# A change to a kernel

A Trainium2 kernel in Tile. Each change is traced through the code before it is run; then its result is given, and at the end why.

## The inputs

From the reference program:

~~~python
D_MODEL = 2048
BATCH = 1
SEQ = 256
DEPTH = 2
N_MIXERS = 2
HEAD_DIM = 128
EPS = 1e-6
FOX_HEADS = D_MODEL // HEAD_DIM
FOX_BLOCK = 128
DIL_PATTERNS = ((128, 1), (512, 4), (2048, 16))
N_GROUPS = len(DIL_PATTERNS)
DIL_SPAN = 128
DIL_HEADS = D_MODEL // (2 * HEAD_DIM)
DIL_V_DIM = D_MODEL // DIL_HEADS
ALIBI_MAX_EXP = 8.0
D_FF = 4 * D_MODEL
N_FOX_LAYERS = (DEPTH + 1) // 2
N_DIL_LAYERS = DEPTH // 2
kernel_name = "fox_dilated_hybrid_trunk"
_drawn_inputs = setup_inputs
def setup_inputs(seed: int = 0) -> dict:
    key = jax.random.key(seed)
    ks = jax.random.split(key, 16)
    D = D_MODEL
    nrm = lambda k, shape, fan_in: jax.random.normal(k, shape, jnp.float32) * fan_in ** -0.5
    x = jax.random.normal(ks[0], (BATCH, SEQ, D), jnp.float32)
    fox_qkv = nrm(ks[1], (N_FOX_LAYERS, D, 3 * FOX_HEADS * HEAD_DIM), D)
    fox_fg = 0.1 * nrm(ks[2], (N_FOX_LAYERS, D, FOX_HEADS), D)
    fox_w_in = jnp.concatenate([fox_qkv, fox_fg], axis=-1)
    fox_b_f = 3.0 + 0.1 * jax.random.normal(ks[3], (N_FOX_LAYERS, FOX_HEADS), jnp.float32)
    fox_q_gain = 1.0 + 0.02 * jax.random.normal(ks[4], (N_FOX_LAYERS, HEAD_DIM), jnp.float32)
    fox_k_gain = 1.0 + 0.02 * jax.random.normal(ks[5], (N_FOX_LAYERS, HEAD_DIM), jnp.float32)
    fox_w_out = nrm(ks[6], (N_FOX_LAYERS, FOX_HEADS * HEAD_DIM, D), FOX_HEADS * HEAD_DIM)
    dil_cols = 2 * N_GROUPS * DIL_HEADS * HEAD_DIM + DIL_HEADS * DIL_V_DIM
    dil_w_in = nrm(ks[7], (N_DIL_LAYERS, D, dil_cols), D)
    dil_q_gain = 1.0 + 0.02 * jax.random.normal(ks[8], (N_DIL_LAYERS, N_GROUPS, HEAD_DIM), jnp.float32)
    dil_k_gain = 1.0 + 0.02 * jax.random.normal(ks[9], (N_DIL_LAYERS, N_GROUPS, HEAD_DIM), jnp.float32)
    dil_w_out = nrm(ks[10], (N_DIL_LAYERS, DIL_HEADS * DIL_V_DIM, D), DIL_HEADS * DIL_V_DIM)
    mix_norm_g = 1.0 + 0.02 * jax.random.normal(ks[11], (DEPTH, D), jnp.float32)
    mlp_norm_g = 1.0 + 0.02 * jax.random.normal(ks[12], (DEPTH, D), jnp.float32)
    mlp_w_up = nrm(ks[13], (DEPTH, D, D_FF), D)
    mlp_w_down = nrm(ks[14], (DEPTH, D_FF, D), D_FF)
    return {"x": x, "fox_w_in": fox_w_in, "fox_b_f": fox_b_f, "fox_q_gain": fox_q_gain,
            "fox_k_gain": fox_k_gain, "fox_w_out": fox_w_out, "dil_w_in": dil_w_in,
            "dil_q_gain": dil_q_gain, "dil_k_gain": dil_k_gain, "dil_w_out": dil_w_out,
            "mix_norm_g": mix_norm_g, "mlp_norm_g": mlp_norm_g,
            "mlp_w_up": mlp_w_up, "mlp_w_down": mlp_w_down}
def setup_inputs(seed=0):
    import zlib
    import numpy as np
    out = dict(_drawn_inputs(seed))
    spreads = {}
    factors = {'fox_b_f': 23.272,
     'fox_q_gain': 8.0,
     'fox_k_gain': 8.0,
     'dil_q_gain': 8.0,
     'dil_k_gain': 8.0,
     'mix_norm_g': 4.687}
    for name, (base, spread) in spreads.items():
        noise = np.random.default_rng([zlib.crc32(name.encode()), seed]).standard_normal(out[name].shape)
        drawn = base * np.exp(spread * noise) if base else spread * noise
        out[name] = __import__('jax').numpy.asarray(drawn.astype(out[name].dtype))
    for name, factor in factors.items():
        out[name] = (out[name] * factor).astype(out[name].dtype)
    return out
~~~

## The kernel

This version passes the check below.

~~~python
import math
from contextlib import ExitStack
import concourse.bass as bass
import concourse.tile as tile
from concourse import mybir
from concourse.masks import make_identity
from concourse._compat import with_exitstack
F32 = mybir.dt.float32
F32R = mybir.dt.float32r
I32 = mybir.dt.int32
AF = mybir.ActivationFunctionType
ALU = mybir.AluOpType
AX = mybir.AxisListType
PSUM = bass.MemoryType.PSUM
P = 128
D = 2048
S = 256
NT = S // P
NC = 512
NX = D // NC
KC = D // P
DFF = 4 * D
FH = 16
DH = 8
EPS = 1e-6
BIG = 1e30
SCALE = 128.0 ** -0.5
DILATION = (1, 4, 16)
SPAN = 128
N_SLOPES = 3 * DH
RAW_BUFS = 5
W_BUFS = 5
W_SUB = 2
RAW_SUB = 2
CUT = 12
S_BUFS = 5
class Jobs:
    def __init__(self):
        self.now = 0
        self.live = []
        self.done = set()
        self.running = False
    def spawn(self, gen):
        self.live.append([self.now, None, gen])
        if not self.running:
            self._run()
    def _run(self):
        self.running = True
        for job in list(self.live):
            while job[0] <= self.now and (job[1] is None or job[1] in self.done):
                try:
                    got = next(job[2])
                except StopIteration:
                    self.live.remove(job)
                    break
                if isinstance(got, int):
                    job[0], job[1] = self.now + got, None
                    if not got:
                        continue
                else:
                    job[1] = got
        self.running = False
    def tick(self):
        self.now += 1
        self._run()
    def need(self, key):
        tries = 0
        while key not in self.done:
            self.tick()
            tries += 1
            assert tries < 10000, key
@with_exitstack
def trunk(ctx: ExitStack, tc, x, fox_w_in, fox_b_f, fox_q_gain, fox_k_gain, fox_w_out, dil_w_in,
          dil_q_gain, dil_k_gain, dil_w_out, mix_norm_g, mlp_norm_g, mlp_w_up, mlp_w_down, out):
    nc = tc.nc
    jobs = Jobs()
    const = ctx.enter_context(tc.tile_pool(name="const", bufs=1))
    act = ctx.enter_context(tc.tile_pool(name="act", bufs=1))
    wpool = ctx.enter_context(tc.tile_pool(name="wpool", bufs=1))
    work = ctx.enter_context(tc.tile_pool(name="work", bufs=1))
    small = ctx.enter_context(tc.tile_pool(name="small", bufs=8))
    dram = ctx.enter_context(tc.tile_pool(name="dram", bufs=1, space=bass.MemoryType.DRAM))
    ps_acc = ctx.enter_context(tc.tile_pool(name="ps_acc", bufs=4, space=PSUM))
    ps_tp = ctx.enter_context(tc.tile_pool(name="ps_tp", bufs=2, space=PSUM))
    ps_sc = ctx.enter_context(tc.tile_pool(name="ps_sc", bufs=2, space=PSUM))
    warm = small.tile([P, 1], F32, tag="warm", name="warm", bufs=1)
    nc.gpsimd.memset(warm, 0.0)
    nc.scalar.activation(warm, warm, AF.Exp)
    ident = const.tile([P, P], F32, name="ident")
    make_identity(nc, ident)
    mhalf = const.tile([P, 8], F32, name="mhalf")
    nc.gpsimd.memset(mhalf, -0.5)
    spare = ps_sc.tile([P, P], F32, tag="sc", name="spare")
    def wake(times):
        for _ in range(times):
            nc.tensor.transpose(spare, ident, ident)
    wake(8)
    gain = const.tile([P, 4 * KC + 8], F32, name="gain")
    MLP_G, FOX_G, DIL_G = 2 * KC, 4 * KC, 4 * KC + 2
    def gain_rows(name, sources, queue=nc.sync):
        rows = work.tile([2 * KC, P], F32, tag="s", name=name, bufs=S_BUFS)
        at = 0
        for src in sources:
            queue.dma_start(rows[at:at + src.shape[0], :], src)
            at += src.shape[0]
        return rows[0:at, :]
    def gain_columns(name, rows, at):
        n = rows.shape[0]
        ps = ps_tp.tile([P, 512], F32, tag="tp", name=f"ps_{name}")
        nc.tensor.transpose(ps[:, :n], rows, ident[:n, :n])
        return nc.vector.tensor_copy(gain[:, at:at + n], ps[:, :n])
    per_chunk = "l (c p) -> (l c) p"
    mix_rows = gain_rows("g_mix", [mix_norm_g.rearrange(per_chunk, p=P)], nc.gpsimd)
    xt = [act.tile([P, NT, NC], F32, tag=f"x{n}", name=f"x{n}") for n in range(NX)]
    xv = x[0].rearrange("(t p) d -> p t d", p=P)
    bf = const.tile([P, FH], F32, name="bf")
    wfs = work.tile([P, KC, 2 * FH], F32R, tag="t1", name="wfs")
    tables = {}
    def distances():
        di = work.tile([P, 3 * P], I32, tag="s", name="di", bufs=S_BUFS)
        nc.gpsimd.iota(di[:, 0:P], pattern=[[-1, P]], base=0, channel_multiplier=1)
        nc.gpsimd.iota(di[:, P:3 * P], pattern=[[-1, 2 * P]], base=P, channel_multiplier=1)
        return di
    def more_constants():
        yield 9
        wf = work.tile([P, KC, FH], F32, tag="t2", name="wf")
        with behind(issued["load"]):
            nc.sync.dma_start(wf, fox_w_in[0][:, 3 * D:3 * D + FH].rearrange("(c p) n -> p c n", p=P))
            nc.sync.dma_start(bf, fox_b_f.to_broadcast([P, FH]))
            qk_rows = gain_rows("g_qk", [fox_q_gain, fox_k_gain, dil_q_gain[0], dil_k_gain[0]])
            mlp_rows = gain_rows("g_mlp", [mlp_norm_g.rearrange(per_chunk, p=P)])
        di = distances()
        yield 6
        with behind(*issued["n0"]):
            nc.scalar.copy(wfs[:, :, 0:FH], wf)
            nc.vector.tensor_sub(wfs[:, :, FH:2 * FH], wf, wfs[:, :, 0:FH].bitcast(F32))
        jobs.done.add("wf")
        yield 1
        gain_columns("g_qk", qk_rows, FOX_G)
        for c in (FOX_G, DIL_G, DIL_G + 1, DIL_G + 2):
            nc.vector.tensor_scalar_mul(gain[:, c:c + 1], gain[:, c:c + 1], SCALE)
        yield 1
        gain_columns("g_mlp", mlp_rows, MLP_G)
        yield 1
        mask = work.tile([P, 3 * P], F32, tag="t0", name="mask")
        nc.vector.tensor_copy(mask, di)
        nc.vector.tensor_scalar(mask, mask, 0.0, None, ALU.is_ge)
        nc.vector.tensor_scalar(mask, mask, BIG, -BIG, ALU.mult, ALU.add)
        tables["mask"] = mask
        jobs.done.add("mask")
    def dilation_tables():
        di = distances()
        yield 2
        df = work.tile([P, 3 * P], F32, tag="s", name="df", bufs=S_BUFS)
        nc.vector.tensor_copy(df, di)
        for g, r in enumerate(DILATION):
            t = work.tile([P, 3 * P], F32, tag=f"t{g}", name=f"dist{g}")
            ok = work.tile([P, 3 * P], F32, tag="s", name=f"ok{g}", bufs=S_BUFS)
            nc.vector.tensor_scalar(ok, df, 0.0, None, ALU.is_ge)
            nc.vector.tensor_scalar(t, df, float(SPAN * r), None, ALU.is_le)
            nc.vector.tensor_mul(ok, ok, t)
            yield 1
            if r > 1:
                ri = work.tile([P, 3 * P], I32, tag="s", name=f"ri{g}", bufs=S_BUFS)
                nc.vector.tensor_scalar(ri, di, r - 1, None, ALU.bitwise_and)
                nc.vector.tensor_copy(t, ri)
                nc.vector.tensor_scalar(t, t, 0.0, None, ALU.is_equal)
                nc.vector.tensor_mul(ok, ok, t)
                yield 1
            nc.vector.tensor_mul(t, df, ok)
            nc.vector.tensor_scalar(ok, ok, -BIG, BIG, ALU.mult, ALU.add)
            nc.vector.tensor_add(t, t, ok)
            tables[g] = t
            jobs.done.add(("table", g))
            yield 1
    plan = []
    def add(w, rows, cols):
        for r in range(rows[0], rows[1], RAW_SUB * P):
            plan.append((w, r, cols))
    def add_pair(*chunks):
        for rows in ((0, CUT * P), (CUT * P, D)):
            for w, cols in chunks:
                add(w, rows, cols)
    def add_out(w):
        add_pair(*((w, [(n * NC, NC)]) for n in range(2)))
        for n in range(2, NX):
            add(w, (0, D), [(n * NC, NC)])
    for j in range(4):
        for part in range(3):
            add(fox_w_in[0], (0, D), [(part * D + j * NC, NC)])
    add_out(fox_w_out[0])
    def add_mlp(l):
        for b in range(4):
            if b == 0:
                add_pair(*((mlp_w_up[l], [(n * NC, NC)]) for n in range(2)))
            for n in range(0 if b else 2, 4):
                add(mlp_w_up[l], (0, D), [(b * D + n * NC, NC)])
            for n in range(NX):
                add(mlp_w_down[l], (b * D, (b + 1) * D), [(n * NC, NC)])
    add_mlp(0)
    for q4 in range(4):
        heads = [[(c, 2 * P), (3 * DH * P + c, 2 * P)] for c in (g * DH * P + q4 * 2 * P for g in range(3))]
        value = [(6 * DH * P + q4 * NC, NC)]
        if q4 == 0:
            add_pair((dil_w_in[0], value), (dil_w_in[0], heads[0]))
        for cols in heads[1:] if q4 == 0 else heads + [value]:
            add(dil_w_in[0], (0, D), cols)
    add_out(dil_w_out[0])
    add_mlp(1)
    issued = {}
    def behind(*instructions):
        stack = ExitStack()
        for i in instructions:
            stack.enter_context(tc.issue_after(getattr(i, "ins", i)))
        return stack
    def move(dst, src):
        with behind(issued["load"]):
            return nc.sync.dma_start(dst, src)
    def hold(first):
        if "held" not in issued:
            return ExitStack()
        with behind(issued["gained"]):
            nc.vector.memset(first, 0.0)
        return behind(*([issued["load"]] if issued["held"] == [] else []))
    state = {"raw": 0, "split": 0}
    raws, splits = [], []
    def load():
        i = state["raw"]
        if i >= len(plan):
            return
        w, r, cols = plan[i]
        t = wpool.tile([P, RAW_SUB, NC], F32, tag="raw", name=f"raw{i}", bufs=RAW_BUFS)
        at = 0
        for c, width in cols:
            src = w[r:r + RAW_SUB * P, c:c + width].rearrange("(c p) n -> p c n", p=P)
            if i:
                with hold(t[:, 0, 0:1]):
                    issued["load"] = nc.sync.dma_start(t[:, :, at:at + width], src)
            else:
                for part, queue in enumerate((nc.sync, nc.scalar)):
                    queue.dma_start(t[:, part, at:at + width], src[:, part, :])
            at += width
        raws.append(t)
        state["raw"] += 1
    def split():
        i = state["split"]
        per = RAW_SUB // W_SUB
        if i >= len(plan) * per:
            return
        raw = raws[i // per][:, (i % per) * W_SUB:(i % per + 1) * W_SUB, :]
        hi = wpool.tile([P, W_SUB, NC], F32R, tag="wh", name=f"wh{i}", bufs=W_BUFS)
        lo = wpool.tile([P, W_SUB, NC], F32R, tag="wl", name=f"wl{i}", bufs=W_BUFS)
        with behind(*([issued["gained"]] if i == 0 else issued.get("n0", []) if i < 2 * W_BUFS else [])):
            for part in ([slice(0, 1), slice(1, 2)] if i < 1 else [slice(0, W_SUB)]):
                issued["cast"] = nc.scalar.copy(hi[:, part, :], raw[:, part, :])
                issued["cut"] = nc.vector.tensor_sub(lo[:, part, :], raw[:, part, :], hi[:, part, :].bitcast(F32))
        splits.append((hi, lo))
        state["split"] += 1
        if state["raw"] == (i + 1) // per + RAW_BUFS - 1:
            load()
    def in_turn(w, apart=NC // 2):
        return w.rearrange("p (b h n) -> p b n h", n=apart, h=2)
    def by_column(acc, apart=NC // 2):
        return acc.rearrange("p (b n h) -> p b h n", n=apart, h=2)
    def halves(t, apart=NC // 2):
        return t.rearrange("p (b h n) -> p b h n", n=apart, h=2)
    used = [0]
    def sums():
        return [ps_acc.tile([P, NC], F32, tag="acc", name=f"acc{used[0]}_{t}") for t in range(NT)]
    def product_steps(acc, keys, lhs, steps):
        for k in steps:
            jobs.need(keys(k))
            i = k % W_SUB
            hi, lo = (in_turn(w[:, i, :]) for w in splits[used[0]])
            ah, al = lhs(k)
            for t in range(NT):
                tok = slice(t * P, (t + 1) * P)
                first, last = k == 0, k == KC - 1
                nc.tensor.matmul(acc[t], ah[:, tok], hi, start=first, stop=False)
                nc.tensor.matmul(acc[t], ah[:, tok], lo, start=False, stop=False)
                issued["product"] = nc.tensor.matmul(acc[t], al[:, tok], hi, start=False, stop=last)
            if i == W_SUB - 1:
                used[0] += 1
                split()
            jobs.tick()
    def product(keys, lhs, post):
        acc = sums()
        product_steps(acc, keys, lhs, range(KC))
        jobs.spawn(post(acc))
    def in_pair(new, steps, posts):
        banks = []
        for n in range(2):
            banks.append(new(n))
            steps(banks[n], range(CUT))
        for n in range(2):
            steps(banks[n], range(CUT, KC))
            jobs.spawn(posts[n](banks[n]))
    def last_product(keys, lhs, ready):
        parts = [(0, slice(0, NC)), (1, slice(0, S)), (1, slice(S, NC))]
        acc = [ps_acc.tile([P, NC], F32, tag="acc", name=f"last{x}") for x in range(len(parts))]
        begin = used[0]
        steps = [(k, x) for k in range(KC // 2) for x in range(len(parts))]
        steps += [(k, x) for x in range(len(parts)) for k in range(KC // 2, KC)]
        for k, x in steps:
            jobs.need(keys(k))
            t, cols = parts[x]
            hi, lo = (in_turn(w[:, k % W_SUB, :])[:, 0, cols.start // 2:cols.stop // 2, :]
                      for w in splits[begin + k // W_SUB])
            ah, al = lhs(k)
            tok = slice(t * P, (t + 1) * P)
            first, last = k == 0, k == KC - 1
            to = acc[x][:, 0:cols.stop - cols.start]
            nc.tensor.matmul(to, ah[:, tok], hi, start=first, stop=False)
            nc.tensor.matmul(to, ah[:, tok], lo, start=False, stop=False)
            nc.tensor.matmul(to, al[:, tok], hi, start=False, stop=last)
            if last:
                ready(to, t, cols)
            if k < KC // 2 and x == len(parts) - 1:
                if k % W_SUB == W_SUB - 1:
                    split()
                jobs.tick()
    def transposed_steps(banks, keys, both, steps):
        for k in steps:
            jobs.need(keys(k))
            i = k % W_SUB
            hi, lo = splits[used[0]]
            tokens = both(k)
            for b in range(NC // P):
                col = slice(b * P, (b + 1) * P)
                def main(first, last):
                    issued["product"] = nc.tensor.matmul(
                        banks[b], hi[:, i, col], in_turn(tokens.rearrange("p x s -> p (x s)"), P // 2), start=first, stop=last)
                def rest():
                    nc.tensor.matmul(banks[b][:, 0:S], lo[:, i, col], in_turn(tokens[:, 0, :], P // 2), start=False, stop=False)
                if k == 0:
                    main(True, False)
                    rest()
                else:
                    rest()
                    main(False, k == KC - 1)
            if i == W_SUB - 1:
                used[0] += 1
                split()
            jobs.tick()
    hT = {}
    rstd = {}
    def norm_begin(tag):
        rstd[tag] = small.tile([P, NT], F32, tag="rstd", name=f"rstd_{tag}", bufs=2)
        hT[tag] = [None] * (KC // 2)
        return small.tile([P, NT, NX], F32, tag="ssp", name=f"ssp_{tag}", bufs=2)
    def transposed_by_dma(tag, col, n):
        tiles = []
        for t in range(NT):
            tile_ = work.tile([P, NC], F32, tag="w", name=f"turned_{tag}_{n}_{t}", bufs=5)
            blocks = dram.tile([4, 32, 4, P], F32, tag="blocks", name=f"blocks_{tag}_{n}_{t}", bufs=4)
            nc.vector.transpose(tile_.rearrange("p (j b r) -> p b j r", j=4, b=4),
                                xt[n][:, t, :].rearrange("p (b j c) -> p b j c", j=4, c=32))
            for i in range(4):
                move(blocks[:, :, i, :].rearrange("j c x -> c j x"),
                     tile_[32 * i:32 * i + 32].rearrange("p (j x) -> p j x", j=4))
            tiles.append((tile_, blocks))
        yield 3
        for tile_, blocks in tiles:
            move(tile_, blocks.rearrange("j c i x -> (j c) (i x)"))
        yield 6
        for half in range(2):
            pr = n * 2 + half
            both = act.tile([P, 2, 2, S], F32R, tag="hT", name=f"hT_{tag}_{pr}", bufs=KC // 2)
            for i in range(2):
                gc = gain[:, col + pr * 2 + i:col + pr * 2 + i + 1]
                for t in range(NT):
                    src = tiles[t][0].rearrange("p (i b r) -> p b i r", i=4, b=4)[:, half * 2 + i]
                    hi, lo = (both[:, i, x, t * P:(t + 1) * P].rearrange("p (i r) -> p i r", i=4) for x in range(2))
                    with behind(issued["cast"]):
                        on_act = nc.scalar.activation(hi, src, AF.Copy, scale=gc)
                    with behind(issued["cut"]):
                        on_dve = nc.vector.scalar_tensor_tensor(lo, src, gc, hi.bitcast(F32), ALU.mult, ALU.subtract)
            issued[tag, pr] = issued[tag] = on_act, on_dve
            hT[tag][pr] = both
            jobs.done.add((tag, pr))
            yield 1
    def norm_chain(tag, col, n, ssp, wait, later):
        yield wait
        if tag != "n0":
            yield from transposed_by_dma(tag, col, n)
        else:
            for half in range(2):
                pr = n * 2 + half
                pt = ps_tp.tile([P, 2, S], F32, tag="tp", name=f"ptx_{tag}_{pr}")
                with behind(*([issued["product"]] if "product" in issued else [])):
                    for i in range(2):
                        for t in range(NT):
                            c = (half * 2 + i) * P
                            issued["transposed"] = nc.tensor.transpose(
                                pt[:, i, t * P:(t + 1) * P], xt[n][:, t, c:c + P], ident)
                both = act.tile([P, 2, 2, S], F32R, tag="hT", name=f"hT_{tag}_{pr}", bufs=KC // 2)
                for i in range(2):
                    gc = gain[:, col + pr * 2 + i:col + pr * 2 + i + 1]
                    on_act = nc.scalar.activation(both[:, i, 0, :], pt[:, i, :], AF.Copy, scale=gc)
                    on_dve = nc.vector.scalar_tensor_tensor(both[:, i, 1, :], pt[:, i, :], gc,
                                                            both[:, i, 0, :].bitcast(F32), ALU.mult, ALU.subtract)
                issued[tag, pr] = issued[tag] = on_act, on_dve
                hT[tag][pr] = both
                jobs.done.add((tag, pr))
                yield 1
        yield later
        with behind(issued["cast"]):
            for t in range(NT):
                junk = work.tile([P, NC], F32, tag="w", name=f"junk_{tag}_{n}_{t}", bufs=5)
                nc.scalar.activation(junk, xt[n][:, t, :], AF.Square, accum_out=ssp[:, t, n:n + 1])
        jobs.done.add((tag, "n", n))
        if n == NX - 1:
            for m in range(NX):
                yield (tag, "n", m)
            ms = small.tile([P, NT], F32, tag="ms", name=f"ms_{tag}", bufs=2)
            rstd[tag, 2] = small.tile([P, NT], F32, tag="rstd2", name=f"rstd2_{tag}", bufs=2)
            nc.vector.tensor_reduce(ms, ssp, AX.X, ALU.add)
            nc.vector.tensor_scalar(ms, ms, 1.0 / D, EPS, ALU.mult, ALU.add)
            nc.gpsimd.tensor_tensor(rstd[tag], ms, mhalf[:, :NT], ALU.pow)
            nc.vector.tensor_mul(rstd[tag, 2], rstd[tag], rstd[tag])
            jobs.done.add((tag, "rstd"))
    def lhs_h(tag):
        def get(k):
            both = hT[tag][k // 2]
            return both[:, k % 2, 0, :], both[:, k % 2, 1, :]
        return get
    def keys_h(tag):
        return lambda k: (tag, k // 2)
    def qk_chain(acc, tag, key, parts):
        yield (tag, "rstd")
        sq = []
        for t in range(NT):
            s = work.tile([P, NC], F32, tag="w", name=f"sq_{key}_{t}", bufs=5)
            nc.scalar.activation(halves(s), by_column(acc[t]), AF.Square, scale=rstd[tag][:, t:t + 1])
            sq.append(s)
        ss = small.tile([P, NT, 4], F32, tag="ss", name=f"ss_{key}")
        for t in range(NT):
            nc.vector.tensor_reduce(ss[:, t, :], sq[t].rearrange("p (h d) -> p h d", h=4), AX.X, ALU.add)
        nc.vector.tensor_scalar(ss, ss, 1.0 / P, EPS, ALU.mult, ALU.add)
        rq = small.tile([P, NT, 4], F32, tag="rq", name=f"rq_{key}")
        nc.gpsimd.tensor_tensor(rq, ss, mhalf.rearrange("p (t h) -> p t h", t=NT), ALU.pow)
        yield 3
        qn = []
        for t in range(NT):
            nc.vector.tensor_scalar_mul(rq[:, t, :], rq[:, t, :], rstd[tag][:, t:t + 1])
            q = work.tile([P, 4, P], F32, tag="w", name=f"qn_{key}_{t}", bufs=5)
            nc.vector.tensor_mul(q.rearrange("p (h g) d -> p h g d", h=2),
                                 acc[t].rearrange("p (g d h) -> p h g d", h=2, g=2),
                                 rq[:, t, :].rearrange("p (h g) -> p h g", h=2).unsqueeze(3).to_broadcast([P, 2, 2, P]))
            qn.append(q)
        turns = []
        for t in range(NT):
            turned = sq[t].rearrange("p (j h r) -> p j h r", j=4, h=4)
            nc.vector.transpose(turned.rearrange("p j h r -> p h j r"),
                                qn[t].rearrange("p h (j c) -> p h j c", c=32))
            blocks = dram.tile([4, 32, 4, P], F32, tag="blocks", name=f"blocks_{key}_{t}", bufs=4)
            for i in range(4):
                move(blocks[:, :, i, :].rearrange("j c x -> c j x"), sq[t][32 * i:32 * i + 32].rearrange("p (j x) -> p j x", j=4))
            turns.append(blocks)
        yield 4
        for t in range(NT):
            move(qn[t], turns[t].rearrange("j c i x -> (j c) (i x)").rearrange("p (h d) -> p h d", h=4))
        yield 7
        for t in range(NT):
            yield 2
            for n, (c, nh, gcol, (whole, hi, lo)) in enumerate(parts):
                keys = hi.shape[2] == S
                src = qn[t].rearrange("p i (h r) -> p h i r", h=4)[:, c // P:c // P + nh]
                to = sq[0].rearrange("p (n i x) -> p n i x", n=2, i=2)[:, n] if t else whole
                with behind(issued["cast"]):
                    nc.scalar.activation(to.rearrange("p h (i r) -> p h i r", i=4), src, AF.Copy, scale=gain[:, gcol:gcol + 1])
                if t == 0 and not keys:
                    continue
                at = slice(t * P, (t + 1) * P) if keys else slice(0, P)
                a, b = (x[:, :, at].rearrange("p i (h n) -> p i h n", h=2) for x in (hi, lo))
                of = to.rearrange("p i (n h) -> p i h n" if keys else "p i (h n) -> p i h n", h=2)
                nc.scalar.copy(a, of)
                with behind(issued["cut"]):
                    nc.vector.tensor_sub(b, of, a.bitcast(F32))
        jobs.done.add(key)
    def v_chain(acc, tag, key, dst):
        yield (tag, "rstd")
        whole, v_hi, v_lo = dst
        by_rstd = [rstd[tag][:, t:t + 1] for t in range(NT)]
        nc.scalar.activation(halves(v_hi), by_column(acc[0]), AF.Copy, scale=by_rstd[0])
        nc.vector.scalar_tensor_tensor(halves(v_lo), by_column(acc[0]), by_rstd[0], halves(v_hi).bitcast(F32),
                                       ALU.mult, ALU.subtract)
        nc.scalar.activation(halves(whole), by_column(acc[1]), AF.Copy, scale=by_rstd[1])
        jobs.done.add(key)
        yield 0
    oT = {}
    def by_token(po):
        return po[:, 0:S].rearrange("p (n b) -> p b n", b=2)
    def pv(pt_sb, vt, cols, o_hi, o_lo, name):
        for i, c in enumerate(cols):
            if i:
                yield 1
            po = ps_sc.tile([P, 512], F32, tag="sc", name=f"po_{name}_{i}")
            whole, v_hi, v_lo = vt
            p_hi, p_lo, p_whole = pt_sb
            with behind(issued["product"]):
                for v, p, first in ((v_hi, p_hi, True), (v_hi, p_lo, False), (v_lo, p_hi, False)):
                    nc.tensor.matmul(po[:, 0:S], v[:, c:c + P], p.rearrange("p (b n) -> p n b", b=2), start=first, stop=False)
                nc.tensor.matmul(by_token(po)[:, 1], whole[:, c:c + P], p_whole, start=False, stop=True)
            hi, lo = (o.rearrange("p (b n) -> p b n", b=2) for o in (o_hi[i], o_lo[i]))
            nc.scalar.copy(hi, by_token(po))
            nc.vector.tensor_sub(lo, by_token(po), hi.bitcast(F32))
    def p_turned(p, name):
        turned = work.tile([P, 4, 3, 32], F32, tag="s", name=f"turned_{name}", bufs=S_BUFS)
        nc.vector.transpose(turned.rearrange("p j b r -> p b j r"), p.rearrange("p (b j c) -> p b j c", b=3, c=32))
        blocks = dram.tile([4, 32, 4, 3 * 32], F32, tag="pblocks", name=f"pblocks_{name}", bufs=4)
        for i in range(4):
            move(blocks[:, :, i, :].rearrange("j c x -> c j x"),
                 turned[32 * i:32 * i + 32].rearrange("p j b r -> p j (b r)"))
        yield 4
        move(turned.rearrange("p i b r -> p (i b r)"), blocks.rearrange("j c i x -> (j c) (i x)"))
        yield 5
        return turned
    def p_split(turned, name):
        p_hi, p_lo = (work.tile([P, S], F32R, tag=f"pT{x}", name=f"pT{x}_{name}", bufs=2) for x in "hl")
        first = turned.rearrange("p i b r -> p b i r")[:, 0:2]
        hi, lo = (x.rearrange("p (b i r) -> p b i r", b=2, i=4) for x in (p_hi, p_lo))
        with behind(issued["cast"]):
            nc.scalar.copy(hi, first)
        with behind(issued["cut"]):
            nc.vector.tensor_sub(lo, first, hi.bitcast(F32))
        return p_hi, p_lo, turned[:, :, 2, :]
    def p_transposed(p, name):
        pt = ps_tp.tile([P, 3 * P], F32, tag="tp", name=f"ptp_{name}")
        for b in range(3):
            nc.tensor.transpose(pt[:, b * P:(b + 1) * P], p[:, b * P:(b + 1) * P], ident)
        p_hi, p_lo = (work.tile([P, S], F32R, tag=f"pT{x}", name=f"pT{x}_{name}", bufs=2) for x in "hl")
        p_whole = work.tile([P, P], F32, tag="s", name=f"pTw_{name}", bufs=S_BUFS)
        nc.scalar.copy(p_hi, pt[:, 0:S])
        nc.vector.tensor_sub(p_lo, pt[:, 0:S], p_hi.bitcast(F32))
        nc.scalar.copy(p_whole, pt[:, S:3 * P])
        return p_hi, p_lo, p_whole
    def heads_pair(name, slot, keys):
        whole = work.tile([P, 2, P], F32, tag=f"qkw{slot}", name=f"{name}w", bufs=1)
        hi, lo = (work.tile([P, 2, S if keys else P], F32R, tag=f"{'k' if keys else 'q'}{x}{slot}",
                            name=f"{name}{x}", bufs=1) for x in "hl")
        return whole, hi, lo
    def values(name):
        whole = work.tile([P, NC], F32, tag="vw", name=f"{name}w", bufs=1)
        v_hi, v_lo = (work.tile([P, NC], F32R, tag=f"v{x}", name=f"{name}{x}", bufs=1) for x in "hl")
        return whole, v_hi, v_lo
    def scores(ps, t, q, k, i):
        (q_whole, q_hi, q_lo), (k_whole, k_hi, k_lo) = q, k
        if t == 0:
            nc.tensor.matmul(ps[:, 0:P], q_whole[:, i, :], k_whole[:, i, :], start=True, stop=True)
            return
        for x, (a, b) in enumerate(((q_hi, k_hi), (q_hi, k_lo), (q_lo, k_hi))):
            nc.tensor.matmul(ps[:, P:3 * P], a[:, i, :], in_turn(b[:, i, :], P // 2), start=x == 0, stop=x == 2)
    c_q = const.tile([P, NT, FH], F32, name="c_q")
    negc = dram.tile([FH, 3 * P], F32, tag="negc", name="negc", bufs=1)
    def gate(tag):
        pf = ps_sc.tile([2 * FH, S], F32, tag="sc", name="pf")
        for k in range(KC):
            for x, h in enumerate(lhs_h(tag)(k)):
                nc.tensor.matmul(pf, wfs[:, k, :], h, start=k + x == 0, stop=k + x == KC)
        jobs.spawn(gate_chain(tag, pf))
    def gate_chain(tag, pf):
        yield (tag, "rstd")
        tri = work.tile([P, P], F32, tag="s", name="tri", bufs=S_BUFS)
        nc.gpsimd.memset(tri, 1.0)
        nc.gpsimd.affine_select(out=tri, in_=tri, compare_op=ALU.is_ge, fill=0.0, base=0,
                                pattern=[[1, P]], channel_multiplier=-1)
        ones = work.tile([P, P], F32, tag="s", name="ones", bufs=S_BUFS)
        nc.gpsimd.memset(ones, 1.0)
        f = work.tile([2 * FH, S], F32, tag="s", name="g_f", bufs=S_BUFS)
        nc.vector.tensor_copy(f, pf)
        yield 3
        pft = ps_sc.tile([P, NT, 2 * FH], F32, tag="sc", name="pft")
        for t in range(NT):
            nc.tensor.transpose(pft[:, t, :], f[:, t * P:(t + 1) * P], ident[:2 * FH, :2 * FH])
        z = small.tile([P, NT, FH], F32, tag="g_z", name="g_z", bufs=1)
        for t in range(NT):
            r = rstd[tag][:, t:t + 1]
            nc.vector.scalar_tensor_tensor(z[:, t, :], pft[:, t, 0:FH], r, bf, ALU.mult, ALU.add)
            nc.vector.scalar_tensor_tensor(z[:, t, :], pft[:, t, FH:2 * FH], r, z[:, t, :], ALU.mult, ALU.add)
        neg = small.tile([P, NT, FH], F32, tag="g_n", name="g_n", bufs=1)
        nc.vector.tensor_scalar(neg, z, -1.0, None, ALU.mult)
        nc.vector.tensor_tensor(neg, neg, z, ALU.min)
        e = small.tile([P, NT, FH], F32, tag="g_e", name="g_e", bufs=1)
        nc.scalar.activation(e, neg, AF.Exp)
        yield 1
        u = small.tile([P, NT, FH], F32, tag="g_u", name="g_u", bufs=1)
        nc.vector.tensor_scalar(u, e, 2.0, None, ALU.add)
        nc.vector.reciprocal(u, u)
        nc.vector.tensor_mul(u, e, u)
        u2 = small.tile([P, NT, FH], F32, tag="g_u2", name="g_u2", bufs=1)
        nc.vector.tensor_mul(u2, u, u)
        s = small.tile([P, NT, FH], F32, tag="g_s", name="g_s", bufs=1)
        nc.vector.tensor_scalar(s, u2, 1.0 / 19.0, None, ALU.mult)
        for odd in (17, 15, 13, 11, 9, 7, 5, 3):
            nc.vector.scalar_tensor_tensor(s, s, 1.0 / odd, u2, ALU.add, ALU.mult)
        nc.vector.scalar_tensor_tensor(s, s, 1.0, u, ALU.add, ALU.mult)
        nc.vector.tensor_scalar(z, z, 0.0, None, ALU.min)
        lf = small.tile([P, NT, FH], F32, tag="g_lf", name="g_lf", bufs=1)
        nc.vector.scalar_tensor_tensor(lf, s, -2.0, z, ALU.mult, ALU.add)
        yield 10
        pc = ps_sc.tile([P, NT, FH], F32, tag="sc", name="pc")
        nc.tensor.matmul(pc[:, 0, :], tri, lf[:, 0, :], start=True, stop=True)
        nc.tensor.matmul(pc[:, 1, :], ones, lf[:, 0, :], start=True, stop=False)
        nc.tensor.matmul(pc[:, 1, :], tri, lf[:, 1, :], start=False, stop=True)
        nc.vector.tensor_copy(c_q, pc)
        yield 1
        pct = ps_sc.tile([FH, S], F32, tag="sc", name="pct")
        for t in range(NT):
            nc.tensor.transpose(pct[:, t * P:(t + 1) * P], c_q[:, t, :], ident)
        ct = work.tile([FH, 3 * P], F32, tag="s", name="g_ct", bufs=S_BUFS)
        nc.vector.tensor_scalar(ct[:, P:], pct, -1.0, None, ALU.mult)
        nc.vector.tensor_copy(ct[:, 0:P], ct[:, P:2 * P])
        move(negc, ct)
        jobs.done.add("gate")
    def fox_head(j, hh, qT, kT, vt):
        h = 4 * j + hh
        at = ((0, 2, 4, 7) if j == 3 else (0, 4, 8, 12))[hh] + 2
        yield ("fq", j)
        yield "gate"
        yield "mask"
        if hh:
            yield ("fk", j)
            yield at - 4
        bias = work.tile([P, 3 * P], F32, tag="bias", name=f"bias{h}", bufs=2)
        move(bias, negc[h:h + 1, :].to_broadcast([P, 3 * P]))
        yield 4
        nc.vector.tensor_add(bias, bias, tables["mask"])
        if hh == 0:
            yield ("fk", j)
            yield 2
        ps = ps_sc.tile([P, 512], F32, tag="sc", name=f"sc_f{h}")
        with behind(issued["product"]):
            for t in range(NT):
                scores(ps, t, qT[hh // 2], kT[hh // 2], hh % 2)
        s = work.tile([P, 3 * P], F32, tag="s", name=f"s_f{h}", bufs=S_BUFS)
        nm = small.tile([P, NT], F32, tag="nm", name=f"nm_f{h}")
        den = small.tile([P, NT], F32, tag="den", name=f"den_f{h}")
        spans = [slice(0, P), slice(P, 3 * P)]
        for t in range(NT):
            nc.vector.scalar_tensor_tensor(s[:, spans[t]], ps[:, spans[t]], c_q[:, t, h:h + 1],
                                           bias[:, spans[t]], ALU.add, ALU.add)
        for t in range(NT):
            nc.vector.tensor_reduce(nm[:, t:t + 1], s[:, spans[t]], AX.X, ALU.max, negate=True)
        yield 1
        for t in range(NT):
            nc.scalar.activation(s[:, spans[t]], s[:, spans[t]], AF.Exp, bias=nm[:, t:t + 1],
                                 accum_out=den[:, t:t + 1])
        yield 1
        nc.vector.reciprocal(den, den)
        for t in range(NT):
            nc.vector.tensor_scalar_mul(s[:, spans[t]], s[:, spans[t]], den[:, t:t + 1])
        if j == 3 and hh > 1:
            yield 2
            pt_sb = p_transposed(s, f"f{h}")
            yield 1
        else:
            turned = yield from p_turned(s, f"f{h}")
            yield ("fv", j)
            pt_sb = p_split(turned, f"f{h}")
        yield 3
        if ("f", h // 2) not in oT:
            oT["f", h // 2] = tuple(
                act.tile([P, 2, S], F32R, tag=f"aT{x}", name=f"oTf{x}_{h}", bufs=KC // 2) for x in "hl")
        hi, lo = oT["f", h // 2]
        yield from pv(pt_sb, vt, [hh * P], [hi[:, h % 2, :]], [lo[:, h % 2, :]], f"f{h}")
        jobs.done.add(("of", h))
    def dil_head(q4, i, qTs, kTs, vt):
        h = 2 * q4 + i
        for g in range(3):
            yield ("dqk", q4, g)
        yield (3 if q4 == 3 else 6) * i + 2
        s = work.tile([P, 3, 3 * P], F32, tag="sd", name=f"sd{h}", bufs=1)
        for g in range(3):
            yield ("table", g)
            ps = ps_sc.tile([P, 512], F32, tag="sc", name=f"sc_d{h}_{g}")
            with behind(issued["product"]):
                for t in range(NT):
                    scores(ps, t, qTs[g], kTs[g], i)
            slope = 2.0 ** (-8.0 * (g * DH + h + 1) / N_SLOPES)
            nc.vector.scalar_tensor_tensor(s[:, g, :], tables[g], -slope, ps[:, 0:3 * P], ALU.mult, ALU.add)
            yield 1
        nm = small.tile([P, NT], F32, tag="nm", name=f"nm_d{h}")
        den = small.tile([P, NT], F32, tag="den", name=f"den_d{h}")
        spans = [slice(0, P), slice(P, 3 * P)]
        for t in range(NT):
            nc.vector.tensor_reduce(nm[:, t:t + 1], s[:, :, spans[t]], AX.XY, ALU.max, negate=True)
        yield 1
        for t in range(NT):
            nc.scalar.activation(s[:, :, spans[t]], s[:, :, spans[t]], AF.Exp, bias=nm[:, t:t + 1],
                                 accum_out=den[:, t:t + 1])
        yield 1
        nc.vector.reciprocal(den, den)
        p = work.tile([P, 3 * P], F32, tag="s", name=f"p_d{h}", bufs=S_BUFS)
        nc.vector.tensor_add(p, s[:, 0, :], s[:, 1, :])
        nc.vector.tensor_add(p, p, s[:, 2, :])
        for t in range(NT):
            nc.vector.tensor_scalar_mul(p[:, spans[t]], p[:, spans[t]], den[:, t:t + 1])
        if (q4, i) == (3, 1):
            yield 2
            pt_sb = p_transposed(p, f"d{h}")
        else:
            turned = yield from p_turned(p, f"d{h}")
            yield ("dv", q4)
            pt_sb = p_split(turned, f"d{h}")
        yield 3
        hi, lo = (act.tile([P, 2, S], F32R, tag=f"aT{x}", name=f"oTd{x}_{h}", bufs=KC // 2) for x in "hl")
        oT["d", h] = hi, lo
        yield from pv(pt_sb, vt, [i * S, i * S + P], [hi[:, 0, :], hi[:, 1, :]], [lo[:, 0, :], lo[:, 1, :]], f"d{h}")
        jobs.done.add(("od", h))
    def dilated(tag):
        for q4 in range(4):
            qTs = [heads_pair(f"dqT{q4}_{g}", g, False) for g in range(3)]
            kTs = [heads_pair(f"dkT{q4}_{g}", 3 + g, True) for g in range(3)]
            vt = values(f"dv{q4}")
            def heads_post(g):
                return lambda acc: qk_chain(acc, tag, ("dqk", q4, g),
                                            [(0, 2, DIL_G + g, qTs[g]), (2 * P, 2, DIL_G + 3 + g, kTs[g])])
            def value_post(acc):
                return v_chain(acc, tag, ("dv", q4), vt)
            if q4 == 0:
                in_pair(lambda n: sums(), lambda acc, ks: product_steps(acc, keys_h(tag), lhs_h(tag), ks),
                        [value_post, heads_post(0)])
            for g in range(1 if q4 == 0 else 0, 3):
                product(keys_h(tag), lhs_h(tag), heads_post(g))
            for i in range(2):
                jobs.spawn(dil_head(q4, i, qTs, kTs, vt))
            if q4:
                product(keys_h(tag), lhs_h(tag), value_post)
    def add_chain(acc, n, then, ready, scale):
        yield scale and (scale, "rstd") or 0
        for t in range(NT):
            at = halves(xt[n][:, t, :])
            if scale:
                nc.vector.scalar_tensor_tensor(at, by_column(acc[t]), rstd[scale, 2][:, t:t + 1], at, ALU.mult, ALU.add)
            else:
                nc.vector.tensor_add(at, at, by_column(acc[t]))
            if ready is not None:
                ready(n, t)
        if then is not None:
            jobs.spawn(then(n))
        yield 0
    def final_add(n, tag):
        def ready(acc, t, cols):
            at = halves(xt[n][:, t, :])[:, 0, :, cols.start // 2:cols.stop // 2]
            sums = acc.rearrange("p (n h) -> p h n", h=2)
            nc.vector.scalar_tensor_tensor(at, sums, rstd[tag, 2][:, t:t + 1], at, ALU.mult, ALU.add)
            dst = out[0][t * P:(t + 1) * P, n * NC:(n + 1) * NC].rearrange("p (h n) -> p h n", h=2)
            (nc.scalar if cols.start else nc.sync).dma_start(dst[:, :, cols.start // 2:cols.stop // 2], at)
        return ready
    def out_proj(keys, lhs, then=None, ready=None, scale=None, pair=False):
        posts = [lambda acc, n=n: add_chain(acc, n, then, ready, scale) for n in range(NX)]
        if pair:
            in_pair(lambda n: sums(), lambda acc, ks: product_steps(acc, keys, lhs, ks), posts)
        for n in range(2 if pair else 0, NX):
            if ready is not None and n == NX - 1:
                last_product(keys, lhs, final_add(n, scale))
            else:
                product(keys, lhs, posts[n])
    def store(n, t):
        nc.sync.dma_start(out[0][t * P:(t + 1) * P, n * NC:(n + 1) * NC], xt[n][:, t, :])
    def up_chain(banks, key, n, aT):
        yield 0
        z = []
        for half in range(2):
            t = work.tile([P, 2, S], F32, tag="w", name=f"z_{key}_{n}_{half}", bufs=5)
            for i in range(2):
                bank = banks[half * 2 + i]
                at = halves(t[:, i, :], P // 2)
                nc.scalar.copy(at, by_column(bank[:, S:2 * S], P // 2))
                nc.vector.tensor_add(at, by_column(bank[:, 0:S], P // 2), at)
            z.append(t)
        for half in range(2):
            pr = n * 2 + half
            a = z[half]
            nc.vector.scalar_tensor_tensor(a, a, 0.0, a, ALU.max, ALU.mult)
            hi = act.tile([P, 2, S], F32R, tag="aTh", name=f"aTh_{key}_{pr}", bufs=KC // 2)
            lo = act.tile([P, 2, S], F32R, tag="aTl", name=f"aTl_{key}_{pr}", bufs=KC // 2)
            nc.scalar.copy(hi, a)
            nc.vector.tensor_sub(lo, a, hi.bitcast(F32))
            aT[pr] = (hi, lo)
            jobs.done.add((key, pr))
            yield 1
    def up_banks(key, n):
        other = (ps_sc, "sc") if n % 2 == 0 else (ps_tp, "tp")
        pools = (other, (ps_acc, "acc"))
        return [pool.tile([P, NC], F32, tag=tag, name=f"up_{key}_{n}_{tag}{i}") for pool, tag in pools for i in range(2)]
    def mlp(tag, **after):
        for b in range(4):
            key = f"{tag}a{b}"
            aT = {}
            posts = [lambda banks, n=n: up_chain(banks, key, n, aT) for n in range(4)]
            def steps(banks, ks):
                transposed_steps(banks, keys_h(tag), lambda k: hT[tag][k // 2][:, k % 2], ks)
            if b == 0:
                in_pair(lambda n: up_banks(key, n), steps, posts)
            for n in range(0 if b else 2, 4):
                banks = up_banks(key, n)
                steps(banks, range(KC))
                jobs.spawn(posts[n](banks))
            out_proj(lambda k: (key, k // 2),
                     lambda k: (aT[k // 2][0][:, k % 2, :], aT[k // 2][1][:, k % 2, :]),
                     scale=tag, **(after if b == 3 else {}))
    def normed(tag, col, wait=lambda n: 2, later=lambda n: 2):
        ssp = norm_begin(tag)
        return lambda n: norm_chain(tag, col, n, ssp, wait(n), later(n))
    first = normed("n0", 0, lambda n: (0, 2, 6, 10)[n], lambda n: (13, 11, 9, 7)[n])
    def load_x(n):
        for t in range(NT) if n == 0 else [slice(0, NT)]:
            with hold(xt[n][:, 0, 0:1]):
                queue = nc.scalar if t == 1 else nc.sync
                issued["load"] = queue.dma_start(xt[n][:, t, :], xv[:, t, n * NC:(n + 1) * NC])
    def rest():
        while state["split"] - used[0] < W_BUFS:
            split()
            yield 1
    load_x(0)
    load()
    gained = gain_columns("g_mix", mix_rows, 0)
    issued["gained"] = gained
    issued["held"] = True
    for what in (load, lambda: load_x(1), load, lambda: load_x(2), load, lambda: load_x(3), load):
        what()
        issued["held"] = []
    del issued["held"]
    jobs.spawn(first(0))
    with behind(issued["transposed"]):
        wake(3)
    split()
    for n in range(1, NX):
        jobs.spawn(first(n))
    jobs.spawn(rest())
    jobs.spawn(more_constants())
    tag = "n0"
    for j in range(4):
        qT = [heads_pair(f"fqT{j}_{i}", i, False) for i in range(2)]
        kT = [heads_pair(f"fkT{j}_{i}", 3 + i, True) for i in range(2)]
        vt = values(f"fv{j}")
        product(keys_h(tag), lhs_h(tag), lambda acc: qk_chain(
            acc, tag, ("fq", j), [(0, 2, FOX_G, qT[0]), (2 * P, 2, FOX_G, qT[1])]))
        if j == 0:
            jobs.need("wf")
            gate(tag)
        product(keys_h(tag), lhs_h(tag), lambda acc: qk_chain(
            acc, tag, ("fk", j), [(0, 2, FOX_G + 1, kT[0]), (2 * P, 2, FOX_G + 1, kT[1])]))
        for hh in range(4):
            jobs.spawn(fox_head(j, hh, qT, kT, vt))
        product(keys_h(tag), lhs_h(tag), lambda acc: v_chain(acc, tag, ("fv", j), vt))
    out_proj(lambda k: ("of", k),
             lambda k: (oT["f", k // 2][0][:, k % 2, :], oT["f", k // 2][1][:, k % 2, :]),
             normed("n1", MLP_G), pair=True)
    jobs.spawn(dilation_tables())
    mlp("n1", then=normed("n2", KC))
    dilated("n2")
    out_proj(lambda k: ("od", k // 2),
             lambda k: (oT["d", k // 2][0][:, k % 2, :], oT["d", k // 2][1][:, k % 2, :]),
             normed("n3", MLP_G + KC), pair=True)
    mlp("n3", ready=store)
    while jobs.live:
        jobs.tick()
_INS = ["x", "fox_w_in", "fox_b_f", "fox_q_gain", "fox_k_gain", "fox_w_out", "dil_w_in", "dil_q_gain",
        "dil_k_gain", "dil_w_out", "mix_norm_g", "mlp_norm_g", "mlp_w_up", "mlp_w_down"]
_OUTS = [((1, 256, 2048), "float32")]
def kernel(**inputs):
    import numpy as _np
    import concourse.bacc as _bacc
    import concourse.tile as _tile
    from concourse import mybir as _mybir
    from concourse.bass_utils import run_bass_kernel_spmd as _run
    nc = _bacc.Bacc("TRN2", target_bir_lowering=False, num_devices=1)
    arrays, args = {}, []
    for name in _INS:
        a = _np.ascontiguousarray(inputs[name])
        arrays[f"in_{name}_dram"] = a
        args.append(nc.dram_tensor(f"in_{name}_dram", a.shape, _mybir.dt.from_np(a.dtype), kind="ExternalInput").ap())
    for i, (shape, dtype) in enumerate(_OUTS):
        dt = _mybir.dt.from_np(_np.dtype(dtype))
        args.append(nc.dram_tensor(f"out_{i}_dram", shape, dt, kind="ExternalOutput").ap())
    with _tile.TileContext(nc) as tc:
        trunk(tc, *args)
    r = _run(nc, [arrays], core_ids=[0])
    got = tuple(r.results[0][f"out_{i}_dram"] for i in range(len(_OUTS)))
    return got[0]
~~~

## The check

Each version is built for the chip and then run in the instruction-level simulator with its race detector on. The run must end, and the outputs must be finite and agree with the reference within bounds. A version can fail by a data race, a semaphore race, a deadlock, NaN or inf, wrong values, a read of memory that it has not written, or a refusal by the build. The simulator fills memory that was never written with NaN and refuses most reads of bytes that still belong to an earlier tile. Tile gives a tile its slot at its first write; tiles of one tag take their slots in the order in which the code first writes them, while other ready work may be reordered; a deadlock over slots is found when the kernel is built. The race detector takes semaphore waits and drains, with what follows from them, as order. Queue order serves between TensorE's matmuls and transposes, except in the row-tile case below; on another engine it does not order a compute instruction's write after an earlier compute instruction's read, whatever the distance. It also counts as data races, when nothing orders them, two engines on one PSUM bank and 32-partition quadrant, reads included; two matmuls from different row tiles of one tiling mode into one bank and quadrant; and two Pool instructions in which different Q7 cores both read or both write the same 16 partitions, the cores being counted from each operand's start partition. A wait on an engine's compute instruction covers its earlier compute instructions. Most reads of SBUF or PSUM bytes last written under another tensor's name are refused, padding included.

## Change 1, to the kernel above

~~~diff
--- before.py
+++ after.py
@@ -40,6 +40,7 @@
         self.live = []
         self.done = set()
         self.running = False
+        self.each_step = lambda: None
     def spawn(self, gen):
         self.live.append([self.now, None, gen])
         if not self.running:
@@ -63,6 +64,7 @@
     def tick(self):
         self.now += 1
         self._run()
+        self.each_step()
     def need(self, key):
         tries = 0
         while key not in self.done:
@@ -74,6 +76,23 @@
           dil_q_gain, dil_k_gain, dil_w_out, mix_norm_g, mlp_norm_g, mlp_w_up, mlp_w_down, out):
     nc = tc.nc
     jobs = Jobs()
+    pinned = {"last": None}
+    def pin():
+        traced = nc.cur_bb.bb.instructions
+        at = len(traced)
+        while at and traced[at - 1] is not pinned["last"]:
+            at -= 1
+        if pinned["last"] is None:
+            at = len(traced)
+        for i in traced[at:]:
+            before = pinned.get(i.engine)
+            if before is not None:
+                tc.add_manual_dep(
+                    i, before.name,
+                    mybir.DependencyInfo(mybir.DependencyClass.NoSync, mybir.DependencyReason.DATA),
+                    reason="in the order of the trace")
+            pinned[i.engine] = i
+        pinned["last"] = traced[-1]
     const = ctx.enter_context(tc.tile_pool(name="const", bufs=1))
     act = ctx.enter_context(tc.tile_pool(name="act", bufs=1))
     wpool = ctx.enter_context(tc.tile_pool(name="wpool", bufs=1))
@@ -669,7 +688,7 @@
         h = 2 * q4 + i
         for g in range(3):
             yield ("dqk", q4, g)
-        yield (3 if q4 == 3 else 6) * i + 2
+        yield (5 if q4 == 3 else 6) * i + 2
         s = work.tile([P, 3, 3 * P], F32, tag="sd", name=f"sd{h}", bufs=1)
         for g in range(3):
             yield ("table", g)
@@ -833,6 +852,8 @@
     jobs.spawn(more_constants())
     tag = "n0"
     for j in range(4):
+        if j == 0:
+            jobs.each_step = lambda: jobs.now >= 24 and pin()
         qT = [heads_pair(f"fqT{j}_{i}", i, False) for i in range(2)]
         kT = [heads_pair(f"fkT{j}_{i}", 3 + i, True) for i in range(2)]
         vt = values(f"fv{j}")
~~~

### Trace

1. The hunks in order. `Jobs.__init__` gains `self.each_step`, a no-op. `tick` calls it after `_run()`. `trunk` gains `pinned` and `pin()`, which adds a NoSync edge from each newly traced instruction to the one traced before it on the same engine. `dil_head` changes the last group's stagger from 3 to 5 ticks (tag `sd`, bufs=1). At `j == 0`, `each_step` becomes `jobs.now >= 24 and pin()`. No tile, shape or operand changes.

2. Bookkeeping of `pin()`. On the first call `pinned["last"]` is None, so `at = len(traced)` and only `last` is set. Later calls walk back to `last` and chain the remainder. `(i, before.name)` puts the later instruction first and the earlier one second, as a NoSync edge "to" the earlier needs. With nothing new traced, the slice is empty. The walk rests on `is` finding the same object again in `nc.cur_bb.bb.instructions`; the builder's lines are not printed, so this stays an open risk.

3. Could the edges alone form a cycle? Data dependences and `behind` edges all lead to instructions already traced (`issued[...]` is set earlier), and the new edges do too. Only slots can point forward: a first write may wait for a reader that is traced later. Each tag must therefore be walked by tick.

4. Tag `sd`. Head 0 starts at T, with `yield 1` after each of three groups, then after the reduction and after the exp. Its last reads, `tensor_add(p, p, s[:, 2, :])`, come at T+5. With the old 3, head 1's first DVE write at T+3 would be pinned before head 0's DVE reduction at T+3 or its adds at T+5. Would that have been a cycle? Yes at T+5. Now head 1 starts at T+5, and `_run` visits head 0 first because it was spawned first. Both resume in the tick that `("dqk", q4, g)` completes, and the `("table", g)` yields cost no tick. The other groups use 6. The change of 3 to 5 closes this.

5. Splits and raws. `split()` follows `used[0] += 1`, so split i+5 is traced after the last product on split i. Raw i+5 is loaded after the cast and cut of raw i. No forward wait.

6. Tag `w`, five slots, first group. `rstd` for n0 is done at tick 19 (10+1+1+7). The fq chain runs at 19 (sq), 22 (qn), 26, 33, 35 (t=0), 37 (t=1). The fk chain runs at 32 (sq) and 35 (qn). At 32 the live tiles are sq0, qn0, qn1 and two new ones: five. At 35 fq's t=0 comes first and frees qn0, which fk's qn0 takes. Fk's qn1 finds sq0, qn1, sq0', sq1', qn0' live, so it needs a release from tick 37. This is a forward wait.

7. Does that wait close a loop? DVE stops at the `tensor_mul` for fk's qn1. Old qn1 is last read by the ScalarE activation for n=1 at 37. Before it in ACT's chain come casts, the n=0 activation into sq0, and the copy into `q_hi`, whose tag is free in j=0. They need `qn` DMAs issued at 26, raws loaded about ten ticks before, and `wh` slots released by matmuls whose `lo` was cut about ten ticks before. None needs DVE work after the blocked multiply. SP may sit at fk's block moves, but the loads needed are ahead of those. ACT reaches the reader and the slot frees, so this delays without locking.

8. Later chains are 16 ticks apart. At +16 t=0 has been traced before the new spawn, leaving sq0 and qn1 plus two; at +18 both go, and qn comes at +19. The norms' turned tiles number at most four (starts 28 and 32 in the pair, each live from +3 to +13).

9. Tags `pTh` and `pTl`, two slots, j=3. Scores fall at 0, 2, 4, 7. Head 2's p_transposed is at 8 and its pv at 12; head 0 splits at 11, pv 14; head 3's p_transposed is at 11, pv 15; head 1 splits at 13, pv 16. At 11 three tiles are wanted. ACT waits at head 3's `p_hi` for PE's pv of head 2 at 12. That needs p values from 8, and the product steps between need old splits and heads below 12 (`range(CUT)` in the pair). PE gets through. At 13 head 1 waits for head 0's pv at 14, whose inputs are from 11 and whose `sc` banks were read out earlier. No loop.

10. The last dilated pair: head 1's p_transposed is at 5+5+2=12 with pv 15 and 16; head 0 splits at 14 with pv 17 and 18. Two tiles live, so the new stagger is safe here also.

11. Tag `s`, five slots. `tri` and `ones` live 19 to 33, `f` 19 to 22, `ct` at 34. Fox heads hold s for two ticks and turned for twelve, spaced four: at most four or five, with the older pv traced first. J=3 peaks at four. `dilation_tables` holds di, df, ok and ri: four. `bias`, two slots: in j=3 head 2's DMA at F+2 follows head 0's read at F+2; head 3's at F+5 follows head 1's at F+4.

12. PSUM. Apart from `up_banks` and `spare`, `sc` and `tp` tiles are read out in the block that writes them, except `pf`, which is copied at tick 19, before pinning begins. `acc` holds two live pairs; qk chains finish reading at +3, and the next pair begins at +16. `last_product` takes three after `add_chain` for n=2 was traced at once. `up_banks` in the pair takes all eight, after the heads and `add_chain` have finished.

13. Single-slot tags. In j=1 `qkw0` is rewritten at 80, after the last score at 64; `v` at 96, after pv at 78. Dilated q/k: head 1's scores end at X+28, the next write is at X+32. `hT` and `aTh` (eight each) are refilled only after the last product that reads them.

14. Races. NoSync edges only restrict order and take away no wait; Tile still emits the semaphores for real dependences. Whether a manual edge could displace a real one between the same pair is not shown. Values do not depend on the order.

15. Weighing. The riskiest new access is DVE's first write of fk's qn1 at tick 35, which waits on an ACT read traced at 37; `nc.scalar.activation(... src ...)` closes it because nothing before it in ACT's chain needs the blocked DVE. What remains is a slot deadlock in an uncounted overlap, or object identity in `pin()`. The forecast is that it passes.

Verdict before the run: it passes the check (chance of passing: 77 in 100).

### Result

The version passed the check.

## Why change 1 passed

A near version deadlocked:

~~~text
DeadlockException: Deadlock detected!
Tile raw525_13155 (needed by I-13156, InstDMACopy from kernel.py::257) is waiting for a slot of tag 'raw' of pool 'wpool' (bufs=5); all of that tag's slots are held by raw520_13018, raw521_13036, raw522_13065, raw523_13089, raw524_13120.
Tile sd7_13138 (needed by I-13144, InstTensorScalarPtr from kernel.py::700) is waiting for a slot of tag 'sd' of pool 'work' (bufs=1); all of that tag's slots are held by sd6_13091.
Tile sc_d7_2_13184 (needed by I-13185, InstMatmult from kernel.py::569) is waiting for a slot of tag 'sc' of pool 'ps_sc' (bufs=2); all of that tag's slots are held by sc_d7_0_13139, sc_d7_1_13159.
[cut]
~~~

From that version to this one:

~~~diff
--- before.py
+++ after.py
@@ -689,5 +689,5 @@
         for g in range(3):
             yield ("dqk", q4, g)
-        yield (3 if q4 == 3 else 6) * i + 2
+        yield (5 if q4 == 3 else 6) * i + 2
         s = work.tile([P, 3, 3 * P], F32, tag="sd", name=f"sd{h}", bufs=1)
         for g in range(3):
~~~

The tightest place is the one `sd` slot. `pin()` chains each engine's instructions in trace order from tick 24 on, so a slot's first write must not be traced before an earlier holder's last access on the same engine. With T the tick of head 6's first score, its `sd6` is written at T, T+1 and T+2, reduced at T+3, exponentiated at T+4 and last read by the `tensor_add` pair at T+5.

With `(3 if q4 == 3 else 6)`, head 7's first write of `sd7` is traced at T+3. DVE must then issue it before the T+5 adds, yet its slot is free only after them: a cycle. The message names it: `sd7_13138`, needed by I-13144, waits while `sd6_13091` holds the slot. The waits on `sc` and `raw` likely follow, since DVE, blocked at that write, neither drains head 7's scores nor issues the cuts traced behind it.

With 5, both fall at T+5, and `_run` resumes head 6 first because it was spawned first, so its adds are traced before the new write. No tick is spare; other groups use 6.

The deciding rule comes from the code's NoSync edges plus slot allocation at first write; the message confirms the blocked pair. Before the change nothing pinned head 7's first write against head 6's adds on DVE (the `behind` edges reach other instructions), so the same stagger of 3 could let the adds go first. A version with 4 is not run.

On a chip. No chip run of this version is shown, and a pass in the simulator leaves that open.

The trace in hindsight. The forecast was right. Step 4 decided it: it derived the T+5 cycle for a stagger of 3 and the `_run` order that removes it at 5, which is what the near run shows.

Step 4 is false in one phrase: the write would be pinned "before head 0's DVE reduction at T+3". Head 0's job runs first in that tick, so its reduction is traced before the write; only the adds at T+5 come after it.

Step 2's doubt about object identity and step 14's about displaced edges rested on unprinted builder lines. The clean simulator run shows neither did harm there. Step 6's forward wait on tag `w` did not lock.

To carry over. When a change pins each engine to trace order, check for every tag that the old holder's last access on an engine is traced before a new first write that this engine must issue, including which job runs first within a shared tick.
